# A change to a kernel

A Trainium2 kernel in Tile for eight cores. Each change is traced through the code before it is run; then its result is given, and at the end why.

## The inputs

From the reference program:

~~~python
D_MODEL = 1024
BATCH = 1
SEQ = 1024
DEPTH = 1
CHUNK = 64
N_META = 16
N_HEADS = 8
HEAD_DIM = 64
V_HEAD_DIM = 2 * HEAD_DIM
ATT_QK = N_HEADS * 2 * HEAD_DIM
ATT_V = N_HEADS * V_HEAD_DIM
CONV_CH = D_MODEL
CONV_K = 31
D_FF = 2816
FFN_CONV_K = 3
QB = 128
NEG_INF = -1e30
IN_COLS = 2 * ATT_QK + ATT_V + 2 * CONV_CH + 2 * D_MODEL
kernel_name = "hybrid_diffattn_conformer_conv_stream_block"
_drawn_inputs = setup_float32
def setup_float32(seed: int = 0) -> dict:
    key = jax.random.key(0)
    ks = jax.random.split(key, 24)
    f32 = jnp.float32
    nrm = lambda k, shape, scale: (jax.random.normal(k, shape, f32) * scale)
    gain = lambda k, shape: 1.0 + 0.05 * jax.random.normal(k, shape, f32)
    L = DEPTH
    return {
        "x": nrm(ks[0], (BATCH, SEQ, D_MODEL), 1.0),
        "meta_tokens": nrm(ks[1], (N_META, D_MODEL), 0.5),
        "norm_mix_w": gain(ks[2], (L, D_MODEL)),
        "w_in": nrm(ks[3], (L, D_MODEL, IN_COLS), D_MODEL ** -0.5),
        "lambda_q1": nrm(ks[4], (L, HEAD_DIM), 0.1),
        "lambda_k1": nrm(ks[5], (L, HEAD_DIM), 0.1),
        "lambda_q2": nrm(ks[6], (L, HEAD_DIM), 0.1),
        "lambda_k2": nrm(ks[7], (L, HEAD_DIM), 0.1),
        "subln_w": gain(ks[8], (L, V_HEAD_DIM)),
        "conv_dw_w": nrm(ks[9], (L, CONV_K, CONV_CH), CONV_K ** -0.5),
        "conv_dw_b": nrm(ks[10], (L, CONV_CH), 0.02),
        "conv_ln_w": gain(ks[11], (L, CONV_CH)),
        "conv_ln_b": nrm(ks[12], (L, CONV_CH), 0.02),
        "w_conv_out": nrm(ks[13], (L, CONV_CH, D_MODEL), CONV_CH ** -0.5),
        "w_out": nrm(ks[14], (L, D_MODEL, D_MODEL), D_MODEL ** -0.5),
        "norm_ffn_w": gain(ks[15], (L, D_MODEL)),
        "w_up": nrm(ks[16], (L, D_MODEL, 2 * D_FF), D_MODEL ** -0.5),
        "ffn_dw_w": nrm(ks[17], (L, FFN_CONV_K, 2 * D_FF), FFN_CONV_K ** -0.5),
        "ffn_dw_b": nrm(ks[18], (L, 2 * D_FF), 0.02),
        "w_down": nrm(ks[19], (L, D_FF, D_MODEL), D_FF ** -0.5),
        "norm_final_w": gain(ks[20], (D_MODEL,)),
    }
def setup_float32(seed=0):
    import zlib
    import numpy as np
    out = dict(_drawn_inputs(seed))
    spreads = {}
    factors = {'lambda_k1': 4.194,
     'lambda_q2': 4.465,
     'conv_dw_b': 4.839,
     'conv_ln_w': 2.966,
     'conv_ln_b': 8.0,
     'ffn_dw_b': 4.263,
     'subln_w': 3.628,
     'norm_ffn_w': 2.941}
    for name, (base, spread) in spreads.items():
        noise = np.random.default_rng([zlib.crc32(name.encode()), seed]).standard_normal(out[name].shape)
        drawn = base * np.exp(spread * noise) if base else spread * noise
        out[name] = __import__('jax').numpy.asarray(drawn.astype(out[name].dtype))
    for name, factor in factors.items():
        out[name] = (out[name] * factor).astype(out[name].dtype)
    return out
def setup_inputs():
    return {k: jnp.asarray(v).astype(jnp.bfloat16) for k, v in setup_float32(0).items()}
~~~

## The kernel

This version passes the check below.

~~~python
import concourse.bass as bass
import concourse.tile as tile
from concourse import mybir
from concourse.libnrt import PhysicalAddress, get_dma_mask_from_physical, logical_to_physical_core_id
from concourse.masks import make_identity
BF = mybir.dt.bfloat16
F32 = mybir.dt.float32
ACT = mybir.ActivationFunctionType
ALU = mybir.AluOpType
AX = mybir.AxisListType
GROUPS = [list(range(8))]
NP = 1040
CHUNKS = [(0, 400), (400, 784), (784, 1040)]
SEC = {"q": 0, "k": 1, "v": 2, "ga": 3, "gb": 4, "gatt": 5, "gconv": 6}
def input_shard_spec():
    ax = ("core_a", "core_b", "hbm")
    return {
        "conv_dw_w": (None, None, ax),
        "conv_dw_b": (None, ax),
    }
def kernel(tc, ins, outs):
    nc = tc.nc
    V, S, G, T, SY = nc.vector, nc.scalar, nc.gpsimd, nc.tensor, nc.sync
    x = ins["x"]
    out = outs[0]
    pid = SY.partition_id()
    from contextlib import ExitStack
    with ExitStack() as es:
        arena = es.enter_context(tc.tile_pool(name="arena", bufs=1))
        const = es.enter_context(tc.tile_pool(name="const", bufs=1))
        work = es.enter_context(tc.tile_pool(name="work", bufs=1))
        small = es.enter_context(tc.tile_pool(name="small", bufs=6))
        att_es = ExitStack()
        dram = es.enter_context(tc.tile_pool(name="dram", bufs=1, space=bass.MemoryType.DRAM))
        rot = att_es.enter_context(tc.tile_pool(name="rot", bufs=2))
        att = att_es.enter_context(tc.tile_pool(name="att", bufs=1))
        psum_es = ExitStack()
        pb = psum_es.enter_context(tc.tile_pool(name="pb", bufs=2, space=bass.MemoryType.PSUM))
        pa_ = psum_es.enter_context(tc.tile_pool(name="pa_", bufs=2, space=bass.MemoryType.PSUM))
        po_ = psum_es.enter_context(tc.tile_pool(name="po_", bufs=1, space=bass.MemoryType.PSUM))
        pf_ = psum_es.enter_context(tc.tile_pool(name="pf_", bufs=1, space=bass.MemoryType.PSUM))
        def psa(shape, dt, name):
            return pa_.tile(shape, dt, name=name, tag="a")
        def pso(shape, dt, name):
            return po_.tile(shape, dt, name=name, tag="o")
        def psf(shape, dt, name):
            return pf_.tile(shape, dt, name=name, tag="f")
        w_co = arena.tile([128, 8, 1024], BF, name="w_co", offset=0)
        w_o = arena.tile([128, 8, 1024], BF, name="w_o", offset=16384)
        nTh = [arena.tile([128, 8, 4, 128], BF, name=f"nT{h}", offset=90112 + 8192 * h) for h in range(2)]
        nTm = arena.tile([128, 8, 16], BF, name="nTm", offset=106496)
        wi = {}
        for n, s in SEC.items():
            wi[n] = arena.tile([128, 8, 128], BF, name=f"wi_{n}", offset=106752 + 2048 * s)
        XOFF = 32768
        U4OFF = 121088
        ident = const.tile([128, 128], BF, name="ident")
        make_identity(nc, ident[:])
        ones_inv = const.tile([128, 128], BF, name="ones_inv")
        V.memset(ones_inv[:], 1.0 / 1024)
        identf = const.tile([128, 128], F32, name="identf")
        V.tensor_copy(identf[:], ident[:])
        onesf = const.tile([128, 128], F32, name="onesf")
        V.memset(onesf[:], 1.0)
        onesb = const.tile([128, 128], BF, name="onesb")
        V.memset(onesb[:], 1.0)
        eps6 = const.tile([128, 1], F32, name="eps6")
        V.memset(eps6[:], 1e-6)
        warm = const.tile([128, 1], F32, name="warm")
        S.activation(warm[:], eps6[:], ACT.Sqrt)
        mhalf = const.tile([128, 1], F32, name="mhalf")
        V.memset(mhalf[:], -0.5)
        def rpow(o, i, eps):
            n = o.shape[0]
            G.tensor_single_scalar(o, i, eps, ALU.add)
            G.tensor_tensor(o, o, mhalf[:n], ALU.pow)
        xl = work.tile([128, 1024], BF, name="xl", tag="xl")
        xm = arena.tile([16, 1024], BF, name="xm", offset=49152)
        vecm = const.tile([8, 128], BF, name="vecm")
        vec1 = const.tile([128, 128], BF, name="vec1")
        vec2 = const.tile([128, 128], BF, name="vec2")
        def rows(name, n):
            a = ins[name]
            a = a[0] if len(a.shape) == 2 else a
            return a.rearrange("(r c) -> r c", c=128)
        def load_wi(n):
            src = ins["w_in"][0].rearrange("(k p) c -> p k c", p=128)
            return SY.dma_start(wi[n][:], src[:, :, bass.ds(pid * 128 + SEC[n] * 1024, 128)])
        SY.dma_start(xl[:], x[0, bass.ds(pid * 128, 128), :])
        S.dma_start(xm[:], ins["meta_tokens"][:, :])
        S.dma_start(vecm[:], rows("norm_mix_w", 8))
        for n in ("gb", "ga", "k"):
            load_wi(n)
        V.memset(vec1[:], 0.0)
        V.memset(vec2[:], 0.0)
        cw = const.tile([8, 4, 128], BF, name="cw")
        V.memset(cw[:], 0.0)
        man = tc.manual_schedule(engines={mybir.EngineType.PE, mybir.EngineType.Activation, mybir.EngineType.DVE, mybir.EngineType.Pool})
        man.__enter__()
        VC1 = const.tile([128, 128], F32, name="VC1")
        VC2 = const.tile([128, 88], F32, name="VC2")
        upad = arena.tile([128, 1072], BF, name="upad", offset=129664)
        S1 = work.tile([128, 8, 2, 130], BF, name="S1")
        S2 = work.tile([128, 8, 130], BF, name="S2")
        kT = att.tile([128, NP], BF, name="kT")
        qT = att.tile([128, NP], BF, name="qT")
        sa = att.tile([128, NP], BF, name="sa")
        vx = att.tile([128, 9, 128], BF, name="vx")
        V.memset(upad[:, 0:30], 0.0)
        V.memset(upad[:, 1070:1072], 0.0)
        V.memset(vx[:, 8, :], 0.0)
        xT = work.tile([128, 8, 130], BF, name="xT")
        ssc = const.tile([128, 4], F32, name="ssc")
        mine = [arena.tile([128, 4, 128], BF, name=f"mine{h}", offset=XOFF + 1024 * h) for h in range(2)]
        wmix = const.tile([128, 8], F32, name="wmix")
        wb = lambda a, b, n: wmix[:, a:b].unsqueeze(2).to_broadcast([128, b - a, n])
        sqj = rot.tile([128, 1024], BF, name="sqj", tag="at")
        S.activation(sqj[:16], xm[:], ACT.Square, scale=1.0 / 32, accum_out=ssc[:16, 3:4])
        S.activation(ssc[:16, 3:4], ssc[:16, 3:4], ACT.Sqrt, bias=eps6[:16])
        pvm = psf([128, 8], BF, "pvm")
        T.transpose(pvm[:], vecm[:], ident[0:8, 0:8])
        V.tensor_copy(wmix[:], pvm[:])
        sqj = rot.tile([128, 1024], BF, name="sqj", tag="at")
        S.activation(sqj[:, 0:576], xl[:, 0:576], ACT.Square, scale=1.0 / 32, accum_out=ssc[:, 0:1])
        V.scalar_tensor_tensor(sqj[:, 576:1024], xl[:, 576:1024], 1.0 / 1024, xl[:, 576:1024], ALU.mult, ALU.mult,
                               accum_out=ssc[:, 1:2])
        V.tensor_single_scalar(ssc[:, 1:2], ssc[:, 1:2], 1e-6, ALU.add)
        S.activation(ssc[:, 2:3], ssc[:, 0:1], ACT.Sqrt, bias=ssc[:, 1:2])
        S.activation(warm[:], eps6[:], ACT.Tanh)
        V.reciprocal(ssc[:, 2:3], ssc[:, 2:3])
        ptl = pb.tile([128, 8, 128], BF, name="ptl", tag="s")
        for k in range(8):
            T.transpose(ptl[:, k, :], xl[:, 128 * k:128 * (k + 1)], ident[:])
        S.copy(xT[:, :, 2:130], ptl[:])
        xn = rot.tile([128, 1024], BF, name="xn")
        pt = pb.tile([128, 8, 128], BF, name="pt", tag="s")
        for h in range(2):
            V.tensor_scalar(xn[:, 512 * h:512 * h + 512], xl[:, 512 * h:512 * h + 512], ssc[:, 2:3], None, ALU.mult)
        for h in range(2):
            for k in range(4 * h, 4 * h + 4):
                T.transpose(pt[:, k, :], xn[:, 128 * k:128 * (k + 1)], ident[:])
            gate_in = V.tensor_tensor(mine[h][:], pt[:, 4 * h:4 * h + 4, :], wb(4 * h, 4 * h + 4, 128), ALU.mult)
        V.reciprocal(ssc[:16, 3:4], ssc[:16, 3:4])
        xnm = rot.tile([128, 1024], BF, name="xn")
        V.tensor_scalar(xnm[:16], xm[:], ssc[:16, 3:4], None, ALU.mult)
        pw = psf([128, 512], F32, "pw")
        for a in range(4):
            T.matmul(pw[:], ident[:], xl[:, 0:512], start=True, stop=True)
        ptm = psa([128, 8, 16], BF, "ptm")
        for k in range(8):
            T.transpose(ptm[:, k, :], xnm[:16, 128 * k:128 * (k + 1)], ident[:16, :16])
        for a in range(4):
            T.matmul(pw[:], ident[:], xl[:, 0:512], start=True, stop=True)
        V.tensor_tensor(nTm[:], ptm[:], wb(0, 8, 16), ALU.mult)
        with tc.collective(replica_groups=GROUPS, shared_outs=[nTh[0][:], nTh[1][:]], sems=2) as cc:
            incs = [cc.remote_dma_broadcast_einops(nTh[h][:].rearrange("p r k f -> p r (k f)"),
                                                   mine[h][:].rearrange("p k f -> p (k f)"),
                                                   remote_sem=cc.sems[h], repeat="R p f -> S p R f") for h in range(2)]
            for h in range(2):
                cc.wait_inc(cc.sems[h], incs[h], acquire=[nTh[h][:]])
        def after_bcast(d):
            tc.add_manual_dep(d.ins, gate_in.ins.name,
                              mybir.DependencyInfo(mybir.DependencyClass.Sync, mybir.DependencyReason.DATA),
                              reason="after the gather has started")
        after_bcast(load_wi("q"))
        wsrc = ins["conv_dw_w"][0]
        SY.dma_start(cw[0:7], wsrc[0:28, :].rearrange("(s r) c -> s r c", r=4))
        SY.dma_start(cw[7:8, 0:3], wsrc[28:31, :].rearrange("(s r) c -> s r c", r=3))
        lam4 = const.tile([128, 4, 64], BF, name="lam4")
        for q, n in enumerate(["lambda_q1", "lambda_k1", "lambda_q2", "lambda_k2"]):
            SY.dma_start(lam4[:, q, :], ins[n][0:1, :].to_broadcast([128, 64]))
        SY.dma_start(vec1[8:16, :], rows("conv_ln_w", 8))
        SY.dma_start(vec1[16:24, :], rows("conv_ln_b", 8))
        SY.dma_start(vec1[24:32, :], rows("norm_ffn_w", 8))
        SY.dma_start(vec1[32:76, :], rows("ffn_dw_b", 44))
        SY.dma_start(vec1[76:77, :], ins["conv_dw_b"][:, :])
        subb = const.tile([128, 128], BF, name="subb")
        SY.dma_start(subb[:], ins["subln_w"][0:1, :].to_broadcast([128, 128]))
        SY.dma_start(vec1[80:124, :], ins["ffn_dw_w"][0, 0].rearrange("(r c) -> r c", c=128))
        SY.dma_start(vec2[0:44, :], ins["ffn_dw_w"][0, 1].rearrange("(r c) -> r c", c=128))
        last_vec = SY.dma_start(vec2[44:88, :], ins["ffn_dw_w"][0, 2].rearrange("(r c) -> r c", c=128))
        for n in ("v", "gconv", "gatt"):
            load_wi(n)
        hh = dram.tile([16, 1024], BF, name="hh")
        SY.dma_start(hh[0:2, :], ins["meta_tokens"][14:16, :])
        SY.dma_start(hh[2:16, :].rearrange("(s t) d -> s t d", t=2),
                    x[0].rearrange("(s t) d -> s t d", t=128)[0:7, 126:128, :])
        def pj(n, c, p, ks=range(8)):
            for k in ks:
                T.matmul(p.rearrange("p (n f) -> p n f", f=128), wi[n][:, k, :], nTh[k // 4][:, 4 * c:4 * c + 4, k % 4, :],
                         start=(k == 0), stop=(k == 7), skip_group_check=True)
        def pjm(n, p):
            for k in range(8):
                T.matmul(p, wi[n][:, k, :], nTm[:, k, :], start=(k == 0), stop=(k == 7), skip_group_check=True)
        th = rot.tile([128, 1024], BF, name="th", tag="xn")
        half = lambda c: slice(512 * c, 512 * c + 512)
        pg = {n: pb.tile([128, 1024], F32, name=f"pj_{n}", tag="s") for n in ("gb", "ga")}
        for n in ("gb", "ga"):
            for c in range(2):
                pj(n, c, pg[n][:, half(c)], range(4))
        pm = pso([128, 512], F32, "pm")
        pjm("gb", pm[:, 0:16])
        pjm("ga", pm[:, 16:32])
        pjm("k", pm[:, 32:48])
        thm = small.tile([128, 16], BF, name="thm")
        S.activation(thm[:], pm[:, 0:16], ACT.Tanh, scale=0.5)
        V.scalar_tensor_tensor(upad[:, 30:46], thm[:], 1.0, pm[:, 16:32], ALU.add, ALU.mult)
        V.tensor_copy(kT[:, 0:16], pm[:, 32:48])
        for n in ("gb", "ga"):
            for c in range(2):
                pj(n, c, pg[n][:, half(c)], range(4, 8))
            for c in range(2):
                if n == "gb":
                    S.activation(th[:, half(c)], pg[n][:, half(c)], ACT.Tanh, scale=0.5)
                else:
                    V.scalar_tensor_tensor(upad[:, 46 + 512 * c:558 + 512 * c], th[:, half(c)], 1.0, pg[n][:, half(c)],
                                           ALU.add, ALU.mult)
        U4 = arena.tile([128, 4, 1068], BF, name="U4", offset=U4OFF)
        for g in range(4):
            for r in range(4):
                last_u4 = SY.dma_start(U4[32 * r:32 * r + 32, g, :], upad[32 * g:32 * g + 32, r:r + 1068])
        xh = work.tile([2, 1024], BF, name="xh")
        SY.dma_start(xh[:], hh[bass.ds(pid * 2, 2), :])
        maskq = const.tile([128, 128], BF, name="maskq")
        maskk = const.tile([128, 64], BF, name="maskk")
        G.memset(maskq[:], 0.0)
        for m in range(2):
            G.memset(maskq[64 * m:64 * m + 1, 0:64], -1e30)
        G.memset(maskk[:], 1.0)
        for c in range(2):
            pk = psa([128, 512], F32, "pj_k")
            pj("k", c, pk[:])
            V.tensor_copy(kT[:, 16 + 512 * c:528 + 512 * c], pk[:])
        pv1 = psa([128, 128], BF, "pv1")
        T.transpose(pv1[:], vec1[:], ident[:])
        V.tensor_copy(VC1[:], pv1[:])
        pv2 = psf([128, 128], BF, "pv2")
        T.transpose(pv2[:], vec2[:], ident[:])
        V.tensor_copy(VC2[:], pv2[:, 0:88])
        lnh = const.tile([128, 16], F32, name="lnh")
        V.tensor_single_scalar(lnh[:], VC1[:, 8:24], 0.5, ALU.mult)
        subw = const.tile([128, 128], F32, name="subw")
        V.tensor_single_scalar(subw[:], subb[:], 0.8, ALU.mult)
        wffn = VC1[:, 24:32]
        bff = VC1[:, 32:76]
        cb = VC1[:, 76:77]
        fw = [VC1[:, 80:124], VC2[:, 0:44], VC2[:, 44:88]]
        lp = const.tile([128, 2, 64], F32, name="lp")
        V.tensor_tensor(lp[:], lam4[:, 0::2, :], lam4[:, 1::2, :], ALU.mult)
        ls = const.tile([128, 2], F32, name="ls")
        V.tensor_reduce(ls[:], lp[:], AX.X, ALU.add)
        le = const.tile([128, 2], F32, name="le")
        S.activation(le[:], ls[:], ACT.Exp)
        nlam = const.tile([128, 1], F32, name="nlam")
        V.tensor_scalar(nlam[:], le[:, 1:2], le[:, 0:1], -0.2, ALU.subtract, ALU.add)
        cw4 = const.tile([128, 4, 8], F32, name="cw4")
        pq = pb.tile([128, 1024], F32, name="pj_q", tag="s")
        pjm("q", pm[:, 48:64])
        S.activation(qT[:, 0:16], pm[:, 48:64], ACT.Copy, scale=0.125)
        for c in range(2):
            pj("q", c, pq[:, half(c)])
        S.activation(qT[:, 528:1040], pq[:, half(1)], ACT.Copy, scale=0.125)
        S.activation(qT[:, 16:528], pq[:, half(0)], ACT.Copy, scale=0.125)
        pc = psa([128, 4, 8], BF, "pc")
        cwg = const.tile([8, 4, 4, 32], BF, name="cwg")
        V.tensor_copy(cwg[:], cw[:].rearrange("s r (g c) -> s g r c", g=4))
        for g in range(4):
            T.transpose(pc[:, g, :], cwg[:, g].rearrange("s r c -> s (r c)"), ident[0:8, 0:8])
        V.tensor_single_scalar(cw4[:], pc[:], 0.5, ALU.mult)
        m32 = const.tile([128, 32], BF, name="m32")
        V.tensor_copy(m32[0:32], ident[0:32, 0:32])
        for r in range(1, 4):
            V.tensor_copy(m32[32 * r:32 * r + 32], ident[32 * r:32 * r + 32, 32 * r:32 * r + 32])
        WC = const.tile([128, 32, 32], BF, name="WC")
        G.tensor_tensor(WC[:], m32[:].unsqueeze(1).to_broadcast([128, 32, 32]),
                        cw4[:].rearrange("p g s -> p (g s)").unsqueeze(2).to_broadcast([128, 32, 32]), ALU.mult)
        def halo_x():
            pt2 = psa([128, 8, 2], BF, "ptl2")
            for k in range(8):
                T.transpose(pt2[:, k, :], xh[:, 128 * k:128 * (k + 1)], ident[0:2, 0:2])
            S.copy(xT[:, :, 0:2], pt2[:])
        def windows(dst, c):
            t0, t1 = CHUNKS[c]
            lo = max(t0, 16)
            s0 = (lo - 16) // 128
            n = (t1 - lo) // 128
            return dst[:, s0:s0 + n, 2:130], lo - t0
        def v3(p, off, n):
            return p[:, off:off + 128 * n].rearrange("p (n f) -> p n f", f=128)
        def do_v(g, mk):
            p = mk([128, 4, 128], F32, f"pv_{g}")
            if g == 2:
                for k in range(8):
                    T.matmul(p[:16, 0, :], nTm[:, k, :], wi["v"][:, k, :], start=(k == 0), stop=(k == 7))
                V.tensor_copy(vx[:16, 8, :], p[:16, 0, :])
                return
            for a in range(4):
                for k in range(8):
                    T.matmul(p[:, a, :], nTh[k // 4][:, 4 * g + a, k % 4, :], wi["v"][:, k, :],
                             start=(k == 0), stop=(k == 7))
            (S.copy if g == 1 else V.tensor_copy)(vx[:, 4 * g:4 * g + 4, :], p[:])
        gatt_p = {}
        def gatt_a(c):
            p = gatt_p[c] = psf([128, 512], F32, f"pj_gatt{c}")[:]
            pj("gatt", c, p, range(4))
            return lambda: None
        def gatt_b(c):
            p = gatt_p[c]
            pj("gatt", c, p, range(4, 8))
            if c == 1:
                pm = OB[:, 432:448]
                pjm("gatt", pm)
            S.activation(sa[:, 16 + 512 * c:528 + 512 * c], p, ACT.Tanh, scale=0.5)
            if c == 1:
                S.activation(sa[:, 0:16], pm, ACT.Tanh, scale=0.5)
            return lambda: None
        def do_gconv(c, mk=psf):
            if c == 2:
                p = OB[:, 416:432]
                pjm("gconv", p)
                S.activation(S1[:, 0, 1, 0:2], p[:, 14:16], ACT.Tanh, scale=0.5)
                return
            p = mk([128, 512], F32, f"pj_gconv{c}")
            pj("gconv", c, p[:])
            return lambda: S.activation(S1[:, 4 * c:4 * c + 4, 1, 2:130], v3(p, 0, 4), ACT.Tanh, scale=0.5)
        def do_conv(c, mk=psf):
            t0, t1 = CHUNKS[c]
            n = t1 - t0
            p = mk([128, 512], F32, f"cv{c}")
            for s in range(8):
                for g in range(4):
                    T.matmul(p[32 * g:32 * g + 32, 0:n], WC[:, g * 8 + s, :], U4[:, g, t0 + 4 * s:t0 + 4 * s + n],
                             start=(s == 0), stop=(s == 7), tile_position=(0, 32 * g))
            def ev():
                dst, off = windows(S1[:, :, 0, :], c)
                S.activation(dst, v3(p, off, dst.shape[1]), ACT.Identity, bias=cb)
                if c == 0:
                    S.activation(S1[:, 0, 0, 0:2], p[:, 14:16], ACT.Identity, bias=cb)
            return ev
        R1 = work.tile([128, 8, 2, 130], BF, name="R1", tag="R1")
        def ex1():
            G.tensor_copy(S1[:, 1:8, 0, 0:2], S1[:, 0:7, 0, 128:130])
            G.tensor_copy(S1[:, 1:8, 1, 0:2], S1[:, 0:7, 1, 128:130])
            with tc.collective(replica_groups=GROUPS, shared_outs=[R1[:]], sems=1) as cc:
                inc = cc.remote_dma_broadcast_einops(
                    R1[:].rearrange("p r a f -> p r (a f)"), S1[:].rearrange("p r a f -> p r (a f)"),
                    remote_sem=cc.sems[0], rearrange="R p S f -> S p R f")
                cc.wait_inc(cc.sems[0], inc, acquire=[R1[:]])
        P = [att.tile([128, 1152], BF, name=f"P{a}") for a in range(4)]
        OB = pso([128, 512], F32, "OB")
        OBb = OB[:].bitcast(BF)
        def gate(i):
            n = 3 if i == 0 else 1
            d = S2[:, i:i + n, 2:130]
            V.scalar_tensor_tensor(d, sa[:, 16 + 128 * i:16 + 128 * (i + n)].rearrange("p (n f) -> p n f", f=128), 1.0, d,
                                   ALU.add, ALU.mult)
        class Tl:
            def __init__(self, n, i):
                self.i, self.buf = i, n % 2
                self.nq, self.q0, self.nk = (16, 0, 0) if i < 0 else (128, 16 + 128 * i, 128 * (i + 1))
                self.n = self.nk + 16
                self.split = self.n > 1024
                self.nt = i + 2
                self.nmx = small.tile([128, 2], F32, name="nmx")
                self.l2 = small.tile([128, 2], F32, name="l2")
                self.cc = small.tile([128, 1], F32, name="cc")
                self.e0 = small.tile([128, 1], F32, name="e0")
                self.oss = small.tile([128, 1], F32, name="oss")
                self.ors = small.tile([128, 1], F32, name="ors")
                self.po = OB[:, 128 * self.buf:128 * self.buf + 128]
                self.pot = OBb[:, 512 + 128 * self.buf:640 + 128 * self.buf]
                self.sp, self.sp2 = {}, {}
            def mt(self, m):
                if m == 0:
                    return OB[:, 400:416]
                if 1 not in self.sp2:
                    self.sp2[1] = psf([128, 16], F32, "mt1")
                return self.sp2[1][:]
            def S(self, m):
                nq, q0, nk = self.nq, self.q0, self.nk
                mm = slice(64 * m, 64 * m + 64)
                sp = self.sp[m] = pb.tile([128, 1024], F32, name=f"s{m}", tag="s")
                for k0 in range(0, nk, 512):
                    kn = min(512, nk - k0)
                    T.matmul(sp[:nq, k0:k0 + kn], qT[mm, q0:q0 + nq], kT[mm, 16 + k0:16 + k0 + kn],
                             start=True, stop=k0 + kn < nk, skip_group_check=True)
                if nk:
                    T.matmul(sp[:nq, nk - 64:nk], maskq[mm, :], maskk[mm, :], start=False, stop=True,
                             skip_group_check=True)
                dst = self.mt(m)[:nq] if self.split else sp[:nq, nk:nk + 16]
                T.matmul(dst, qT[mm, q0:q0 + nq], kT[mm, 0:16], start=True, stop=True, skip_group_check=True)
            def pz(self, m):
                G.memset(P[2 * m + self.buf][:self.nq, self.n:self.nk + 128], 0.0)
            def mx(self, m):
                nq = self.nq
                nn = self.nk if self.split else self.n
                V.tensor_reduce(self.nmx[:nq, m:m + 1], self.sp[m][:nq, 0:nn], AX.X, ALU.max, negate=True)
                if self.split:
                    nm2 = small.tile([128, 1], F32, name="nm2")
                    V.tensor_reduce(nm2[:], self.mt(m), AX.X, ALU.max, negate=True)
                    V.tensor_tensor(self.nmx[:, m:m + 1], self.nmx[:, m:m + 1], nm2[:], ALU.min)
            def ex(self, m):
                nq = self.nq
                Pm = P[2 * m + self.buf]
                nn = self.nk if self.split else self.n
                S.activation(Pm[:nq, 0:nn], self.sp[m][:nq, 0:nn], ACT.Exp, bias=self.nmx[:nq, m:m + 1],
                             accum_out=self.l2[:nq, m:m + 1])
                if self.split:
                    l3 = small.tile([128, 1], F32, name="l3")
                    S.activation(Pm[:nq, nn:nn + 16], self.mt(m), ACT.Exp, bias=self.nmx[:nq, m:m + 1],
                                 accum_out=l3[:nq])
                    V.tensor_tensor(self.l2[:nq, m:m + 1], self.l2[:nq, m:m + 1], l3[:nq], ALU.add)
            def c0(self):
                nq = self.nq
                V.tensor_tensor(self.cc[:nq], self.l2[:nq, 0:1], nlam[:nq], ALU.mult)
                G.tensor_scalar(self.e0[:nq], self.l2[:nq, 0:1], self.l2[:nq, 0:1], 1e-6, ALU.mult, ALU.mult)
            def d1(self):
                nq = self.nq
                rl = small.tile([128, 1], F32, name="rl")
                V.reciprocal(rl[:nq], self.l2[:nq, 1:2])
                self.D1 = rot.tile([128, 128], BF, name="D1")
                self.ATs = rot.tile([128, 9, 128], BF, name="ATs", tag="at")
                V.tensor_scalar(self.D1[:nq, :nq], ident[:nq, :nq], self.cc[:nq], rl[:nq], ALU.mult, ALU.mult)
            def AT(self, g0, pat=None):
                nq = self.nq
                gn = min(4, self.nt - g0)
                if gn <= 0:
                    return lambda eng: None
                pat = psa([128, 4, 128], F32, "pat") if pat is None else pat
                for a in range(gn):
                    ks = slice(128 * (g0 + a), 128 * (g0 + a) + 128)
                    T.matmul(pat[:, a, :nq], P[self.buf][:nq, ks], ident[:nq, :nq], start=True, stop=False)
                    T.matmul(pat[:, a, :nq], P[2 + self.buf][:nq, ks], self.D1[:nq, :nq], start=False, stop=True)
                return lambda eng: eng(self.ATs[:, g0:g0 + gn, :nq], pat[:, 0:gn, :nq])
            def own_bank(self, b):
                self.po = b[:, 0:128]
                self.pot = b[:, 128:192].bitcast(BF)
            def AV(self):
                nq, nt = self.nq, self.nt
                for kt in range(nt):
                    T.matmul(self.po[:nq, :], self.ATs[:, kt, :nq], vx[:, kt if kt < nt - 1 else 8, :],
                             start=(kt == 0), stop=(kt == nt - 1), skip_group_check=True)
            def sq(self):
                nq = self.nq
                osq = rot.tile([128, 128], F32, name="osq")
                S.activation(osq[:nq], self.po[:nq], ACT.Square, scale=128 ** -0.5, accum_out=self.oss[:nq])
                G.tensor_tensor(self.ors[:nq], self.oss[:nq], self.e0[:nq], ALU.add)
                G.tensor_tensor(self.ors[:nq], self.ors[:nq], mhalf[:nq], ALU.pow)
            def fin_a(self):
                nq = self.nq
                on = rot.tile([128, 128], BF, name="on")
                V.scalar_tensor_tensor(on[:nq], self.po[:nq], self.ors[:nq], subw[:nq], ALU.mult, ALU.mult)
                self.on = on
            def fin_p(self):
                nq = self.nq
                T.transpose(self.pot[:, :nq], self.on[:nq, :], ident[:nq, :nq])
            def fin_b(self):
                i = self.i
                if i < 0:
                    V.scalar_tensor_tensor(S2[:, 0, 0:2], sa[:, 14:16], 1.0, self.pot[:, 14:16], ALU.add, ALU.mult)
                elif i in (7, 0, 1, 2):
                    V.tensor_copy(S2[:, i, 2:130], self.pot)
                else:
                    V.scalar_tensor_tensor(S2[:, i, 2:130], sa[:, self.q0:self.q0 + 128], 1.0, self.pot, ALU.add, ALU.mult)
        w_in_flight = [last_u4, last_u4]
        def load_w(dst, src):
            d = SY.dma_start(dst, src)
            tc.add_manual_dep(d.ins, w_in_flight[-2].ins.name,
                              mybir.DependencyInfo(mybir.DependencyClass.Sync, mybir.DependencyReason.DATA),
                              reason="pace")
            w_in_flight.append(d)
        for w, n in ((w_co, "w_conv_out"), (w_o, "w_out")):
            src = ins[n][0].rearrange("(k p) c -> p k c", p=128)
            for k in range(0, 8, 2):
                load_w(w[:, k:k + 2, :], src[:, k:k + 2, :])
        wu_src = ins["w_up"][0].rearrange("(k p) c -> p k c", p=128)
        wu = {}
        for b in range(11):
            for h in range(2):
                idx = 2 * b + h
                off = 32768 + 4096 * idx if idx < 14 else 90112 + 4096 * (idx - 14)
                wu[b, h] = arena.tile([128, 8, 256], BF, name=f"wu{idx}", offset=off)
        wd = {}
        def load_u(idx):
            b, h = idx // 2, idx % 2
            load_w(wu[b, h][:], wu_src[:, :, 2816 * h + 256 * b:2816 * h + 256 * (b + 1)])
        wd_src = ins["w_down"][0].rearrange("(i p) c -> p i c", p=128)
        def load_d(b):
            wd[b] = arena.tile([128, 2, 1024], BF, name=f"wd{b}", offset=122880 + 4096 * b if b < 3 else 4096 * (b - 3))
            load_w(wd[b][:], wd_src[:, 2 * b:2 * b + 2, :])
        def hold_loads(after):
            w_in_flight.append(after)
            w_in_flight.append(after)
        wf = const.tile([128, 1024], BF, name="wf")
        load_w(wf[:], ins["norm_final_w"][:].unsqueeze(0).to_broadcast([128, 1024]))
        load_u(0)
        load_u(1)
        b8 = lambda a: a.unsqueeze(1).to_broadcast([128, 8, 130])
        def tstat(p, c, src):
            for o, lo in ((0, 2), (1, 0)):
                for k in range(8):
                    T.matmul(p[:, c + o:c + o + 1], src[:, k, lo:lo + 128], ones_inv[:, 0:1], start=(k == 0), stop=(k == 7))
        def spread(p, cols, dt=F32):
            n = len(cols)
            idn, one = (identf, onesf) if dt == F32 else (ident, onesb)
            R = work.tile([128, 2, 128], dt, name=f"R{dt}")
            Rh = work.tile([2, 2, 2], dt, name=f"Rh{dt}")
            for a, col in enumerate(cols):
                V.tensor_scalar(R[:, a, :], idn[:], col[:, 0:1], None, ALU.mult)
                V.tensor_scalar(Rh[:, a, :], idn[0:2, 0:2], col[0:2, 1:2], None, ALU.mult)
            T.matmul(p[:, 0:128 * n], one[:], R[:, 0:n, :].rearrange("p a f -> p (a f)"), start=True, stop=True)
            T.matmul(p[:, 256:256 + 2 * n], one[0:2, :], Rh[:, 0:n, :].rearrange("p a f -> p (a f)"), start=True, stop=True)
        usq = work.tile([128, 8, 130], BF, name="usq", tag="usq")
        z2 = work.tile([128, 2, 8, 130], BF, name="z", tag="z")
        z = z2[:, 0]
        thz = work.tile([128, 8, 130], BF, name="thz", tag="thz")
        st = work.tile([128, 4], F32, name="st")
        var = work.tile([128, 2], F32, name="var")
        prs = work.tile([128, 2, 130], BF, name="prs")
        def ln1():
            hold["r1"] = G.tensor_tensor(usq[:, 0:4], R1[:, 0:4, 0, :], R1[:, 0:4, 0, :], ALU.mult)
            S.activation(usq[:, 4:8], R1[:, 4:8, 0, :], ACT.Square)
        hold = {}
        def ln2():
            hold["pst"] = pst = OB[:, 448:452]
            tstat(pst, 0, R1[:, :, 0, :])
            tstat(pst, 2, usq)
        def ln2b(c):
            if c == 0:
                V.tensor_copy(st[:], hold["pst"])
            elif c == 1:
                V.tensor_tensor(var[:], st[:, 0:2], st[:, 0:2], ALU.mult)
            elif c == 2:
                V.tensor_tensor(var[:], st[:, 2:4], var[:], ALU.subtract)
            else:
                V.tensor_scalar(var[:], var[:], 0.0, 1e-5, ALU.max, ALU.add)
                G.tensor_tensor(var[:], var[:], mhalf[:].to_broadcast([128, 2]), ALU.pow)
        def ln3():
            pr = psa([128, 260], F32, "pr")
            spread(pr, [var, st], BF)
            hold["pr"] = pr
        def ln3b():
            pr = hold["pr"]
            S.copy(prs[:, :, 2:130], pr[:, 0:256].rearrange("p (a f) -> p a f", a=2))
            S.copy(prs[:, :, 0:2], pr[:, 256:260].rearrange("p (a f) -> p a f", a=2))
        def ln4(c):
            for eng, a, b in ((V, 0, 6), (G, 6, 8)):
                bc = lambda c: prs[:, c, :].unsqueeze(1).to_broadcast([128, b - a, 130])
                if c == 0:
                    eng.tensor_tensor(z[:, a:b], R1[:, a:b, 0, :], bc(1), ALU.subtract)
                else:
                    eng.tensor_tensor(z[:, a:b], z[:, a:b], bc(0), ALU.mult)
        def ln5(ks):
            for k in ks:
                if k < 4:
                    V.tensor_scalar(z[:, k, :], z[:, k, :], lnh[:, k:k + 1], lnh[:, 8 + k:9 + k], ALU.mult, ALU.add)
                else:
                    S.activation(z[:, k, :], z[:, k, :], ACT.Identity, scale=lnh[:, k:k + 1], bias=lnh[:, 8 + k:9 + k])
        def ln5b():
            S.activation(thz[:], z, ACT.Tanh)
        def ln6():
            V.scalar_tensor_tensor(usq[:], thz[:], 1.0, z, ALU.add, ALU.mult)
        m2 = work.tile([128, 8, 130], BF, name="m2", tag="m2")
        GRP = ((0, 3), (3, 3), (6, 2))
        def dgroup(w, rhs, n):
            j0, jn = GRP[n]
            p = (psa if n % 2 else psf)([128, 3, 130], F32, "dm")
            for a in range(jn):
                for k in range(8):
                    T.matmul(p[:, a, :], w[:, k, 128 * (j0 + a):128 * (j0 + a + 1)], rhs[:, k, :],
                             start=(k == 0), stop=(k == 7))
            return j0, jn, p[:, 0:jn, :]
        def post_co(g):
            j, n, p = g
            V.scalar_tensor_tensor(m2[:, j:j + n, :], R1[:, j:j + n, 1, :], 1.0, p, ALU.add, ALU.mult)
        vcp, scp = V.tensor_copy, S.copy
        order = [7, 0, 1, 2, 6, 5, 4, 3, -1]
        tl = {0: Tl(0, order[0]), 1: Tl(1, order[1])}
        for m in range(2):
            tl[0].pz(m)
            tl[1].pz(m)
        tl[0].S(0)
        tl[0].mx(0)
        tl[0].S(1)
        tl[0].ex(0)
        tl[0].mx(1)
        do_v(0, psa)
        tl[0].ex(1)
        tl[1].S(0)
        tl[1].mx(0)
        tl[1].ex(0)
        do_v(1, psa)
        do_v(2, psa)
        tl[1].S(1)
        def two(a, b):
            def ev():
                a()
                b()
            return ev
        fill = [
            (lambda: do_gconv(0, psf), lambda: (do_gconv(2), do_gconv(1, psa))[1], {}),
            (lambda: do_conv(0, psf), lambda: do_conv(1, psa), {}),
            (lambda: do_conv(2, psf), None, {"end": [ex1]}),
            (lambda: gatt_a(1), None, {"evac": [halo_x], "end": [ln1]}),
            (lambda: gatt_b(1), None, {"evac": [ln2, lambda: ln2b(0), lambda: ln2b(1), lambda: ln2b(2), lambda: ln2b(3)],
                                       "end": [lambda: gate(7), ln3, ln3b]}),
            (lambda: gatt_a(0), None, {"mx1": [lambda: ln4(0)], "evac": [lambda: ln4(1)], "end": [lambda: ln5((4, 5, 0, 1))]}),
            (lambda: gatt_b(0), None, {"mx1": [lambda: ln5((2, 3))], "ex1": [lambda: ln5((6, 7))], "evac": [ln5b], "end": [ln6]}),
        ]
        co = {}
        def co_block(j):
            g = (0, 0, 0, 1, 1, 1, 2, 2)[j]
            if j in (0, 3, 6):
                co[g] = (psf if g == 2 else psa)([128, 3, 130], F32, f"dm{g}")
            for k in range(8):
                T.matmul(co[g][:, j - 3 * g, :], w_co[:, k, 128 * j:128 * j + 128], usq[:, k, :],
                         start=(k == 0), stop=(k == 7))
        tl[2] = Tl(2, order[2])
        tl[2].S(0)
        for n in range(7):
            fa, fb, side = fill[n]
            def do(place):
                for f in side.get(place, ()):
                    f()
            old, prev, cur, nxt, nn = tl.get(n - 2), tl.get(n - 1), tl[n], tl[n + 1], tl[n + 2]
            cur.c0()
            do("c0")
            cur.d1()
            nxt.mx(1)
            do("mx1")
            nxt.ex(1)
            do("ex1")
            if old:
                old.fin_a()
            do("fin_a")
            nn.mx(0)
            e0 = cur.AT(0)
            e1 = cur.AT(4)
            if old:
                old.fin_p()
            nn.S(1)
            if old:
                old.fin_b()
            e0(scp)
            e1(vcp)
            cur.AT(8)(vcp)
            nn.pz(0)
            nn.pz(1)
            nn.ex(0)
            do("evac")
            f1 = fa() if fa else None
            if prev:
                prev.AV()
                prev.sq()
            if n < 2:
                f1()
                fb()()
            if n + 3 < 9:
                tl[n + 3] = Tl(n + 3, order[n + 3])
                tl[n + 3].S(0)
            if n >= 2:
                f1()
            do("end")
            if n == 3:
                hold_loads(hold["r1"])
                for idx in range(2, 14):
                    load_u(idx)
        c5, c6, c7, c8 = tl[5], tl[6], tl[7], tl[8]
        c7.c0()
        c7.d1()
        c8.mx(1)
        c8.ex(1)
        c6.own_bank(psf([128, 512], F32, "pol"))
        c6.AV()
        c6.sq()
        e0 = c7.AT(0)
        e1 = c7.AT(4)
        c8.c0()
        c8.d1()
        c7.own_bank(pb.tile([128, 1024], F32, name="pol7", tag="s")[:, 0:512])
        b8 = pb.tile([128, 1024], F32, name="pol8", tag="s")
        c8.own_bank(b8[:, 512:1024])
        e8 = c8.AT(0, b8[:, 0:512].rearrange("p (a f) -> p a f", a=4))
        e0(scp)
        e1(vcp)
        e8(scp)
        c5.fin_a()
        c5.fin_p()
        c7.AV()
        c8.AV()
        c7.sq()
        c8.sq()
        c5.fin_b()
        gate(0)
        c6.fin_a()
        c6.fin_p()
        c6.fin_b()
        co_block(0)
        c7.fin_a()
        c8.fin_a()
        c7.fin_p()
        c8.fin_p()
        c7.fin_b()
        c8.fin_b()
        V.tensor_copy(S2[:, 1:8, 0:2], S2[:, 0:7, 128:130])
        R2 = work.tile([128, 8, 130], BF, name="R2")
        with tc.collective(replica_groups=GROUPS, shared_outs=[R2[:]], sems=1) as cc:
            inc = cc.remote_dma_broadcast_einops(R2[:], S2[:], remote_sem=cc.sems[0], rearrange="R p S f -> S p R f")
            cc.wait_inc(cc.sems[0], inc, acquire=[R2[:]])
        mT = work.tile([128, 8, 130], BF, name="mT")
        for j in range(1, 8):
            co_block(j)
            if j in (2, 5, 7):
                g = j // 3
                post_co((GRP[g][0], GRP[g][1], co[g][:, 0:GRP[g][1], :]))
        for j, n in GRP:
            got_r2 = V.tensor_tensor(mT[:, j:j + n], m2[:, j:j + n], R2[:, j:j + n], ALU.add)
        h2 = work.tile([128, 8, 130], F32, name="h2", tag="z")
        hsq = work.tile([128, 8, 130], BF, name="hsq", tag="usq")
        hw = work.tile([128, 8, 130], BF, name="hw", tag="R1")
        def post_o(j, n, p):
            V.scalar_tensor_tensor(h2[:, j:j + n, :], p, 0.5, xT[:, j:j + n, :], ALU.mult, ALU.add)
            S.activation(hsq[:, j:j + n, :], h2[:, j:j + n, :], ACT.Square)
            V.tensor_tensor(hw[:, j:j + n, :], h2[:, j:j + n, :], wffn[:, j:j + n].unsqueeze(2).to_broadcast([128, n, 130]),
                            ALU.mult)
        for n in range(3):
            post_o(*dgroup(w_o, mT, n))
        S.activation(warm[:], eps6[:], ACT.Silu)
        hb = work.tile([128, 8, 128], BF, name="hb", tag="m2")
        S.copy(hb[:], h2[:, :, 2:130])
        r2 = work.tile([128, 2], F32, name="r2")
        r2b = work.tile([128, 130], F32, name="r2b")
        n2 = work.tile([128, 8, 130], BF, name="n2", tag="thz")
        psum_es.close()
        att_es.close()
        rot = es.enter_context(tc.tile_pool(name="ffn", bufs=2, reuse_waits="tile"))
        hold_loads(got_r2)
        for b, us in ((0, ()), (1, ()), (2, ()), (3, ()), (4, (14, 15)), (5, (16, 17)), (6, (18, 19)), (7, (20, 21)), (8, ()), (9, ()), (10, ())):
            load_d(b)
            for idx in us:
                load_u(idx)
        with tc.tile_pool(name="pa", bufs=1, space=bass.MemoryType.PSUM) as pa, \
                tc.tile_pool(name="pu", bufs=6, space=bass.MemoryType.PSUM) as pu:
            acc = [pa.tile([128, 512], F32, name=f"acc{h}") for h in range(2)]
            RAW = 4
            ups, aTs = {}, {}
            def up(i, h):
                b, o = i // 2, 128 * (i % 2)
                if h == 0:
                    ups[i] = pu.tile([128, 2, 130], F32, name="up")
                src = hw if i < RAW else n2
                for k in range(8):
                    T.matmul(ups[i][:, h, :], wu[b, h][:, k, o:o + 128], src[:, k, :], start=(k == 0), stop=(k == 7))
            gs = {}
            def st_n(i):
                pn = rot.tile([128, 2, 130], F32, name="pn")
                V.tensor_tensor(pn[:], ups[i][:], r2b[:].unsqueeze(1).to_broadcast([128, 2, 130]), ALU.mult)
                ups[i] = pn
            def st_a(i):
                gs[i] = []
                for h in range(2):
                    ci = 22 * h + i
                    g0 = rot.tile([128, 128], F32, name=f"g0{h}")
                    S.activation(g0[:], ups[i][:, h, 2:130], ACT.Identity, bias=bff[:, ci:ci + 1], scale=fw[2][:, ci:ci + 1])
                    gs[i].append(g0)
            def st_b(i):
                for t, h in ((1, 0), (1, 1), (0, 0), (0, 1)) if i < 21 else ((1, 0), (0, 0), (1, 1), (0, 1)):
                    ci = 22 * h + i
                    g1 = rot.tile([128, 128], F32, name=f"g{t}{h}b")
                    V.scalar_tensor_tensor(g1[:], ups[i][:, h, t:t + 128], fw[t][:, ci:ci + 1], gs[i][h][:],
                                           ALU.mult, ALU.add)
                    gs[i][h] = g1
            def st_c(i):
                sg = rot.tile([128, 128], F32, name="sg")
                S.activation(sg[:], gs[i][0][:], ACT.Silu)
                aTs[i] = rot.tile([128, 128], BF, name="aT", bufs=3)
                (G if i < 21 else V).tensor_tensor(aTs[i][:], sg[:], gs[i][1][:], ALU.mult)
            def down(i):
                for h in range(2):
                    T.matmul(acc[h][:], aTs[i][:], wd[i // 2][:, i % 2, 512 * h:512 * h + 512],
                             start=(i == 0), stop=False, skip_group_check=True)
                if i == 0:
                    for j in range(8):
                        T.matmul(acc[j // 4][:, 128 * (j % 4):128 * (j % 4) + 128], hb[:, j, :], ident[:], start=False, stop=False,
                                 skip_group_check=True)
            up(0, 0)
            stt = pu.tile([128, 2, 130], F32, name="up")
            tstat(stt[:, 0, :], 0, hsq)
            V.tensor_single_scalar(r2[:], stt[:, 0, 0:2], 1e-6, ALU.add)
            G.tensor_tensor(r2[:], r2[:], mhalf[:].to_broadcast([128, 2]), ALU.pow)
            up(0, 1)
            up(1, 0)
            up(1, 1)
            spr = pu.tile([128, 2, 130], F32, name="up")[:].rearrange("p a f -> p (a f)")
            spread(spr, [r2])
            V.tensor_copy(r2b[:, 2:130], spr[:, 0:128])
            V.tensor_copy(r2b[:, 0:2], spr[:, 256:258])
            for i in (2, 3):
                up(i, 0)
                up(i, 1)
            st_n(0)
            for k in (0, 4):
                V.tensor_tensor(n2[:, k:k + 4, :], hw[:, k:k + 4, :],
                                r2b[:].unsqueeze(1).to_broadcast([128, 4, 130]), ALU.mult)
            for i in range(23):
                if i < 22:
                    st_a(i)
                if i + 1 < RAW:
                    st_n(i + 1)
                if i:
                    st_c(i - 1)
                if i < 22:
                    st_b(i)
                if i + 4 < 22:
                    up(i + 4, 0)
                    up(i + 4, 1)
                if i:
                    down(i - 1)
            man.__exit__(None, None, None)
            fss = small.tile([128, 3], F32, name="fss")
            accw = [rot.tile([128, 512], F32, name=f"accw{h}", bufs=1) for h in range(2)]
            fin = [rot.tile([128, 512], BF, name=f"fin{h}", bufs=1) for h in range(2)]
            for h in range(2):
                fs = rot.tile([128, 512], BF, name="fs")
                S.activation(fs[:], acc[h][:], ACT.Square, scale=1.0 / 32, accum_out=fss[:, h:h + 1])
                V.tensor_tensor(accw[1 - h][:], acc[1 - h][:], wf[:, 512 * (1 - h):512 * (1 - h) + 512], ALU.mult)
            frs = fss[:, 2:3]
            G.tensor_scalar(frs, fss[:, 0:1], fss[:, 1:2], 1e-6, ALU.add, ALU.add)
            G.tensor_tensor(frs, frs, mhalf[:], ALU.pow)
            S.activation(fin[0][:], accw[0][:], ACT.Copy, scale=frs)
            V.tensor_scalar(fin[1][:], accw[1][:], frs, None, ALU.mult)
        grp = [(1, 3), (4, 5), (2, 7), (6,)]
        fall = [[arena.tile([128, len(g), 512], BF, name=f"fall{a}{h}", offset=90112 + 2048 * (4 * h + a)) for h in range(2)]
                for a, g in enumerate(grp)]
        slot = {r: (a, g.index(r)) for a, g in enumerate(grp) for r in g}
        with tc.collective(replica_groups=GROUPS, shared_outs=[f[:] for p in fall for f in p], sems=14) as cc:
            for arm in tc.SwitchCoreId([mybir.EngineType.Pool]):
                r = arm.logical % 8
                phys = [logical_to_physical_core_id(arm.logical - r + a, arm.node_id_4) for a in range(8)]
                mask = [get_dma_mask_from_physical(p, phys[0]) for p in phys]
                if r:
                    to = PhysicalAddress.from_phys(phys[0], node_id=arm.node_id_4)
                    a, o = slot[r]
                    for h in range(2):
                        cc.remote_dma(fall[a][h][:, o, :], fin[h][:], remote_sem=cc.sems[2 * r - 2 + h], pid=to.pnc,
                                      routing_id=to.rid, dma_engine_mask=mask[r])
                else:
                    cc.wait_entry_barrier(synchronizes=[])
                    for h in range(2):
                        for a, g in enumerate(grp):
                            for r in g:
                                cc.wait_inc(cc.sems[2 * r - 2 + h], mask[r].bit_count(), acquire=[fall[a][h][:]])
        orows = out[0].rearrange("(r p) d -> p r d", p=128)
        with tc.If(pid == 0):
            for h in range(2):
                SY.dma_start(orows[:, 0, 512 * h:512 * h + 512], fin[h][:])
            for h in range(2):
                for a, g in enumerate(grp):
                    step = g[1] - g[0] if len(g) > 1 else 1
                    SY.dma_start(orows[:, g[0]:g[-1] + 1:step, 512 * h:512 * h + 512], fall[a][h][:])
~~~

## The check

Each version is built for the chip and then run in the instruction-level simulator with its race detector on. The run must end, and the outputs must be finite and agree with the reference within bounds. A version can fail by a data race, a semaphore race, a deadlock, NaN or inf, wrong values, a read of memory that it has not written, or a refusal by the build. The simulator fills memory that was never written with NaN and refuses most reads of bytes that still belong to an earlier tile. Tile gives a tile its slot at its first write; tiles of one tag take their slots in the order in which the code first writes them, while other ready work may be reordered; a deadlock over slots is found when the kernel is built. The race detector takes semaphore waits and drains, with what follows from them, as order. Queue order serves between TensorE's matmuls and transposes, except in the row-tile case below; on another engine it does not order a compute instruction's write after an earlier compute instruction's read, whatever the distance. It also counts as data races, when nothing orders them, two engines on one PSUM bank and 32-partition quadrant, reads included; two matmuls from different row tiles of one tiling mode into one bank and quadrant; and two Pool instructions in which different Q7 cores both read or both write the same 16 partitions, the cores being counted from each operand's start partition. A wait on an engine's compute instruction covers its earlier compute instructions. Most reads of SBUF or PSUM bytes last written under another tensor's name are refused, padding included.

## Change 1, to the kernel above

~~~diff
--- before.py
+++ after.py
@@ -421,12 +421,14 @@
                 self.D1 = rot.tile([128, 128], BF, name="D1")
                 self.ATs = rot.tile([128, 9, 128], BF, name="ATs", tag="at")
                 V.tensor_scalar(self.D1[:nq, :nq], ident[:nq, :nq], self.cc[:nq], rl[:nq], ALU.mult, ALU.mult)
-            def AT(self, g0, pat=None):
+            def AT(self, g0, pat=None, heat=0):
                 nq = self.nq
                 gn = min(4, self.nt - g0)
                 if gn <= 0:
                     return lambda eng: None
                 pat = psa([128, 4, 128], F32, "pat") if pat is None else pat
+                for a in range(heat):
+                    T.matmul(pat[:].rearrange("p a f -> p (a f)"), ident[:], qT[:, 0:512], start=True, stop=True, skip_group_check=True)
                 for a in range(gn):
                     ks = slice(128 * (g0 + a), 128 * (g0 + a) + 128)
                     T.matmul(pat[:, a, :nq], P[self.buf][:nq, ks], ident[:nq, :nq], start=True, stop=False)
@@ -602,10 +604,9 @@
             (lambda: do_conv(0, psf), lambda: do_conv(1, psa), {}),
             (lambda: do_conv(2, psf), None, {"end": [ex1]}),
             (lambda: gatt_a(1), None, {"evac": [halo_x], "end": [ln1]}),
-            (lambda: gatt_b(1), None, {"evac": [ln2, lambda: ln2b(0), lambda: ln2b(1), lambda: ln2b(2), lambda: ln2b(3)],
-                                       "end": [lambda: gate(7), ln3, ln3b]}),
-            (lambda: gatt_a(0), None, {"mx1": [lambda: ln4(0)], "evac": [lambda: ln4(1)], "end": [lambda: ln5((4, 5, 0, 1))]}),
-            (lambda: gatt_b(0), None, {"mx1": [lambda: ln5((2, 3))], "ex1": [lambda: ln5((6, 7))], "evac": [ln5b], "end": [ln6]}),
+            (lambda: gatt_b(1), None, {"evac": [ln2, lambda: ln2b(0), lambda: ln2b(1), lambda: ln2b(2), lambda: ln2b(3)]}),
+            (lambda: gatt_a(0), None, {"mx1": [ln3], "evac": [ln3b, lambda: gate(7)], "end": [lambda: ln4(0)]}),
+            (lambda: gatt_b(0), None, {"mx1": [lambda: ln4(1)], "evac": [lambda: ln5(range(8))]}),
         ]
         co = {}
         def co_block(j):
@@ -634,7 +635,7 @@
                 old.fin_a()
             do("fin_a")
             nn.mx(0)
-            e0 = cur.AT(0)
+            e0 = cur.AT(0, heat=3 if n >= 3 else 0)
             e1 = cur.AT(4)
             if old:
                 old.fin_p()
@@ -668,12 +669,13 @@
         c5, c6, c7, c8 = tl[5], tl[6], tl[7], tl[8]
         c7.c0()
         c7.d1()
+        c6.own_bank(psf([128, 512], F32, "pol"))
+        c6.AV()
         c8.mx(1)
         c8.ex(1)
-        c6.own_bank(psf([128, 512], F32, "pol"))
-        c6.AV()
         c6.sq()
-        e0 = c7.AT(0)
+        ln5b()
+        e0 = c7.AT(0, heat=3)
         e1 = c7.AT(4)
         c8.c0()
         c8.d1()
@@ -681,20 +683,21 @@
         b8 = pb.tile([128, 1024], F32, name="pol8", tag="s")
         c8.own_bank(b8[:, 512:1024])
         e8 = c8.AT(0, b8[:, 0:512].rearrange("p (a f) -> p a f", a=4))
-        e0(scp)
+        e0(vcp)
         e1(vcp)
         e8(scp)
         c5.fin_a()
-        c5.fin_p()
         c7.AV()
         c8.AV()
+        c5.fin_p()
         c7.sq()
         c8.sq()
+        ln6()
         c5.fin_b()
-        gate(0)
         c6.fin_a()
         c6.fin_p()
         c6.fin_b()
+        gate(0)
         co_block(0)
         c7.fin_a()
         c8.fin_a()
~~~

### Trace

1. The hunks in order.
   - `AT` gains `heat`. When it is nonzero, that many `T.matmul` write the whole `pat` bank (psa, tag "a", bufs=2) from `ident` and `qT[:, 0:512]`.
   - `fill[4..6]`: `ln3` moves from the end of n=4 to mx1 of n=5. `ln3b` and `gate(7)` move to evac of n=5. `ln4(0)` goes to the end of n=5, `ln4(1)` to mx1 of n=6, and `ln5(range(8))` to evac of n=6. `ln5b` and `ln6` leave the loop. Tiles touched, among others: `pr` (psa), `prs`, `z`, `thz`, `usq`, `S2`.
   - In the loop, `heat=3` from n=3 on.
   - Tail: `c6.own_bank` and `c6.AV` go before `c8.mx(1)`, `ln5b` after `c6.sq`, and `c7.AT(0)` gets heat.
   - Tail: `e0(vcp)` replaces `e0(scp)`, `c5.fin_p` goes after `c8.AV`, `ln6` before `c5.fin_b`, and `gate(0)` after `c6.fin_b`.

2. Is the heat matmul legal? `pat` is [128,4,128] F32, so 512 fp32, which is 2 KiB, one bank. The moving operand `qT[:, 0:512]` is [128,512] BF and the stationary `ident` is [128,128] BF. Both lie in SBUF and N=512 is the limit. At c7 `pat` is None, so psa supplies the same shape. `qT` was written in three pieces, `0:16`, `16:528` and `528:1040`, before `tl[0].S(0)`, so no NaN is read.

3. Does heat leave a residue in the result? It uses `start=True, stop=True`. The first real matmul for each `a` is `start=True`, which per the Trainium skill's PSUM page clears the bits of the bank and overwrites. The second, `start=False`, adds on columns just set. For n=3, nt=4 and gn=4; for n=4, nt=8; for n=5, nt=7; for n=6, nt=6; for c7, nt=5. nq is 128 in each, so every column read, `pat[:, 0:gn, :nq]`, is overwritten. Later starts clear bits of finished columns only, not their data. The writes share K=128, hence one row tile, and TensorE order serves. Values are closed.

4. Does heat race with an earlier reader of the bank? It is now the first write of `pat`, so the slot wait falls on it. The preceding holder's evacuation on V or S must release the tile first, and Tile attaches that wait there.

5. Slots of psa at n=5, in code order: `ln3` writes `pr` at mx1; `e0 = cur.AT(0, heat=3)` writes a second tile; `e1 = cur.AT(4)` has min(4, 7-4)=3 blocks and writes a third. Only two slots exist, and `ln3b`, the reader of `pr`, is traced at evac, after all three. Can AT(4) ever get a slot?

6. First candidate: the slot of `pr`. Its release needs `S.copy(prs...)`. On S that stands after `nn.ex(0)`, which writes `P[0 + buf]`. nn is n+2, of the same parity as cur, so `nn.ex(0)` must wait until `cur.AT(4)` has read `P[self.buf]`. AT(4) waiting on `pr` would thus close a cycle: AT(4), `ln3b`, `nn.ex(0)`, AT(4).

7. Second candidate: the slot of AT(0). Its reader is `e0(scp)`, on S after `nxt.ex(1)` and before `nn.ex(0)`. `nxt.ex(1)` needs `nxt.mx(1)` on V, which needs `nxt.S(1)` from n=4. `e0` needs only the AT(0) matmuls and a free `ATs`. The last holder of that `ATs` slot is tile 3, whose AV ran as `prev.AV` at n=4. So `e0` can run while PE stands at AT(4), and it releases the slot. V reaches `nn.mx(0)` without needing AT(4); `old.fin_b` and `e1` come later on V. With slots taken from a free pool at first write, AT(4) takes AT(0)'s slot and the cycle of step 6 is not formed. A strict rotation would form it. Tile's scheduler is described as allocating from a free pool, so the stall is finite, though this rests on that description.

8. Does AT(0) itself get a slot beside `pr`? The n=4 tiles were evacuated by `e0` and `e1` of n=4. Tile 4 has nt=8, so `AT(8)` is empty, and `halo_x` ended at n=3. One slot is free.

9. Do the inputs of the moved layer norm precede their reads? `var` and `st` come from `ln2b(0..3)` at evac of n=4; `ln3` reads them at n=5. `prs` is written by `ln3b` at evac of n=5 and read by `ln4(0)` at the end of n=5 and by `ln4(1)` at mx1 of n=6. `ln5` covers k=0..7 once each at evac of n=6: 0 to 3 on V, 4 to 7 on S, where the old pieces (4,5,0,1), (2,3) and (6,7) give the same set. `ln5b` writes `thz` on S in the tail, then `ln6` writes `usq` on V. `co_block(0)` reads `usq` later in code, so it reads the new value. The old readers of `usq`, the `tstat` matmuls, are tracked.

10. Gates. `gate(7)` needs `S2[:, 7]` from tile 0's `fin_b` at n=2 and the second half of `sa` from `gatt_b(1)` at n=4, both before evac of n=5. `gate(0)` covers 0..2, whose `fin_b` ran at n=3..5, and the first half of `sa` from n=6. It still precedes `V.tensor_copy(S2[:, 1:8, 0:2]...)`. Each runs once. `c7.fin_b` applies its own gate to row 3.

11. Tail order on each queue. PE: c6.AV, c7.AT(0), c7.AT(4), c8.AT, c7.AV, c8.AV, c5.fin_p, c6.fin_p, `co_block(0)`. S: c8.ex(1), c6.sq, `ln5b`, `e8`, c7.sq, c8.sq. V: c8.mx(1), c8.d1, `e0`, `e1`, c5.fin_a, `ln6`, c5.fin_b. c8.AV needs `e8`, which needs c8.AT and S reaching it; `ln5b` needs `z` from n=6. c5.fin_p needs c5.fin_a, which follows `e1` on V, and `e1` needs c7.AT(4). `ln6` needs `thz` and `z`. No arrow points back. `c6.own_bank(psf(...))` takes the only "f" slot, freed by the Tanh of `gatt_b(0)` at n=6.

12. Banks in the tail: c5's `po` and `pot` lie in OB, while c6, c7 and c8 own other tiles. The delayed c5.fin_p transpose clears OB's bits with no accumulation open there. `e0` and `e1` are now both on V, reading two psa banks. `e8` on S reads the left bank of `b8`, while c8.AV writes the right one, columns 512 and up. No conflict between engines is seen.

13. Weighing: the only serious doubt is the third psa tile at n=5. It is escaped through `e0(scp)`, which stands before `nn.ex(0)` on S and frees AT(0)'s bank. Were slots rotated, the build would report a deadlock first. The riskiest new access otherwise is the heat write, closed by the `start=True` matmul that follows in each block. The forecast is a pass, with D as the alternative.

Verdict before the run: it passes the check (chance of passing: 70 in 100).

### Result

The version passed the check.

## Why change 1 passed

A near version read memory that it had not written, or went out of bounds:

~~~text
concourse.bass_interp.WorkerFailure: Worker process crashed during simulation: 1 (exit code 1), 2 (exit code 1), 3 (exit code 1), 4 (exit code 1), 5 (exit code 1), 6 (exit code 1), 7 (exit code 1), 8 (exit code 1)
Worker 1 raised RuntimeError: Attempt to read data for sbuf tensor xT_188 (id: 41) accessed memory that's partially uninitialized
(The other workers' errors are in this exception's `raised`, and on stderr.)
~~~

From that version to this one:

~~~diff
--- before.py
+++ after.py
@@ -429,5 +429,5 @@
                 pat = psa([128, 4, 128], F32, "pat") if pat is None else pat
                 for a in range(heat):
-                    T.matmul(pat[:], ident[:], xT[:, 0:4, 0:128], start=True, stop=True, skip_group_check=True)
+                    T.matmul(pat[:].rearrange("p a f -> p (a f)"), ident[:], qT[:, 0:512], start=True, stop=True, skip_group_check=True)
                 for a in range(gn):
                     ks = slice(128 * (g0 + a), 128 * (g0 + a) + 128)
~~~

Three extra matmuls per iteration, from n=3, need an operand that is entirely written by then. This version streams `qT[:, 0:512]`. Its bytes come from `qT[:, 0:16]` and `qT[:, 16:528]`, both written before `tl[0].S(0)`.

The near version streamed `xT[:, 0:4, 0:128]`. Its columns 2 to 127 come from `S.copy(xT[:, :, 2:130], ptl[:])`, but columns 0 and 1 come only from `halo_x`, in the "evac" of n=3. The first heated call, `cur.AT(0, heat=3 if n >= 3 else 0)`, stands ahead of that in the same iteration. Hence "sbuf tensor xT_188 ... partially uninitialized". The rule is the checker's, behind the message: no read by a plain matmul such as this one of bytes not yet written, even when the result is discarded.

The heat values vanish because every column that `e0` reads is rewritten with `start=True`. The Trainium skill's PSUM page says such a matmul clears the bits and overwrites.

The other tight place is `tag="a"`: `pr`, `AT(0)` and `AT(4)` share two banks at n=5. `e0(scp)`, ahead of `nn.ex(0)` on ScalarE, can free one bank before `ln3b`.

On a chip. No chip run of this version is shown, and a pass in the simulator leaves that open.

The trace in hindsight. Step 2 decided the operand: it names the writers of `qT` ahead of the first read, which is what the near version lacked for `xT`. Step 3 recounts correctly: nt is 4, 8, 7, 6 for n=3 to 6 and 5 for c7, so `gn` is 4 each time.



Step 7 rested on a description of slot allocation ("allocating from a free pool"). The pass settles that doubt: three `psa` tiles at n=5 with `ln3b` after them did not deadlock. The strict rotation named as the alternative is not run. The pass also settles, for the simulator, the reordered tail of steps 11 and 12.

To carry over. When filler matmuls are added to a pipeline, check that every column of their operand has been written before the first iteration that issues them, halo columns included, even if the product is overwritten.
